# A change to a kernel

A Trainium2 kernel in raw Bass for eight cores. Each change is traced through the code before it is run; then its result is given, and at the end why.

## The inputs

From the reference program:

~~~python
D_MODEL = 1024
BATCH = 4
SEQ = 4096
DEPTH = 2
CHUNK = 64
Q_BLOCK = 128
EPS = 1e-6
N_A = DEPTH // 2
N_B = DEPTH - N_A
N_DENSE = (DEPTH + 1) // 2
N_MOE = DEPTH // 2
RET_QK_DIM = 256
RET_HEADS = D_MODEL // RET_QK_DIM
RET_V_DIM = 2 * RET_QK_DIM
RET_THETA = 10000.0
DIFF_HEAD_DIM = 64
DIFF_HEADS = D_MODEL // (2 * DIFF_HEAD_DIM)
DIFF_V_DIM = 2 * DIFF_HEAD_DIM
ROPE_THETA = 500000.0
ROPE_DIM = DIFF_HEAD_DIM // 4
FFN_DIM = 256 * math.ceil(8 * D_MODEL / 3 / 256)
N_EXPERTS = 8
TOP_K = 2
EXPERT_DIM = 7 * D_MODEL // 2
kernel_name = "yoco_retention_diffattn_moe"
def setup_inputs(seed: int = 0) -> dict:
    key = jax.random.key(seed)
    ks = jax.random.split(key, 24)
    D = D_MODEL
    def w(k, shape, fan_in):
        return jax.random.normal(k, shape, jnp.float32) * (fan_in ** -0.5)
    def gain(k, shape):
        return 1.0 + 0.01 * jax.random.normal(k, shape, jnp.float32)
    ret_in_cols = 2 * RET_HEADS * RET_QK_DIM + 2 * RET_HEADS * RET_V_DIM
    ret_v = RET_HEADS * RET_V_DIM
    diff_w = DIFF_HEADS * DIFF_V_DIM
    return {
        "x": jax.random.normal(ks[0], (BATCH, SEQ, D), jnp.float32),
        "ln_mix": gain(ks[1], (DEPTH, D)),
        "ln_ffn": gain(ks[2], (DEPTH, D)),
        "ret_w_in": w(ks[3], (N_A, D, ret_in_cols), D),
        "ret_w_o": w(ks[4], (N_A, ret_v, D), ret_v),
        "kv_norm": gain(ks[5], (D,)),
        "w_kv": w(ks[6], (D, DIFF_HEADS * 2 * DIFF_HEAD_DIM + diff_w), D),
        "diff_w_q": w(ks[7], (N_B, D, DIFF_HEADS * 2 * DIFF_HEAD_DIM), D),
        "lam_q1": 0.1 * jax.random.normal(ks[8], (N_B, DIFF_HEAD_DIM), jnp.float32),
        "lam_k1": 0.1 * jax.random.normal(ks[9], (N_B, DIFF_HEAD_DIM), jnp.float32),
        "lam_q2": 0.1 * jax.random.normal(ks[10], (N_B, DIFF_HEAD_DIM), jnp.float32),
        "lam_k2": 0.1 * jax.random.normal(ks[11], (N_B, DIFF_HEAD_DIM), jnp.float32),
        "diff_subln": gain(ks[12], (N_B, DIFF_V_DIM)),
        "diff_w_o": w(ks[13], (N_B, diff_w, D), diff_w),
        "ffn_w_gu": w(ks[14], (N_DENSE, D, 2 * FFN_DIM), D),
        "ffn_w_down": w(ks[15], (N_DENSE, FFN_DIM, D), FFN_DIM),
        "moe_router": w(ks[16], (N_MOE, D, N_EXPERTS), D),
        "moe_w_gu": w(ks[17], (N_MOE, N_EXPERTS, D, 2 * EXPERT_DIM), D),
        "moe_w_down": w(ks[18], (N_MOE, N_EXPERTS, EXPERT_DIM, D), EXPERT_DIM),
        "final_norm": gain(ks[19], (D,)),
    }
~~~

## The kernel

This version passes the check below. Parts that the changes do not touch are left out, as marked.

~~~python
import bisect
import math
from contextlib import ExitStack
import numpy as np
import concourse.bass as bass
import concourse.mybir as mybir
from concourse.bass_utils import run_bass_kernel_spmd
F32 = mybir.dt.float32
BF16 = mybir.dt.bfloat16
AF = mybir.ActivationFunctionType
ALU = mybir.AluOpType
ENGS = ("pe", "act", "dve", "pool", "sp")
D = 1024
S = 4096
NCORE = 8
EPS = 1e-6
# ... lines 17 to 22 stand in the diff
    def __init__(self, name=""):
        self.name = name
        self.w = None
        self.r = []
        self.dsem = None
        self.dcnt = 0
class KB:
    def __init__(self, nc, es):
        self.nc = nc
        self.es = es
        self.eng = {"pe": nc.tensor, "act": nc.scalar, "dve": nc.vector,
                    "pool": nc.gpsimd, "sp": nc.sync}
        self.sem = {e: es.enter_context(nc.semaphore("c_" + e)) for e in ENGS}
# ... lines 36 to 47 left out
    def sb(self, name, shape, dt, es=None):
        return (es or self.es).enter_context(self.nc.sbuf_tensor("s_" + name, list(shape), dt))
    def ps(self, name, shape, dt, es=None):
        return (es or self.es).enter_context(self.nc.psum_tensor("p_" + name, list(shape), dt))
    def dram(self, name, shape, dt, kind="Internal"):
        return self.nc.dram_tensor(name, list(shape), dt, kind=kind).ap()
    def _token_for(self, e, seq):
# ... lines 55 to 58 left out
        ins = self.last[e]
        assert ins is not None and self.seq[e] >= seq, (e, seq, self.seq[e])
        ins.then_inc(self.sem[e], 1)
# ... lines 62 to 66 left out
    def _wait(self, e, tok):
        if tok is None:
            return
        if tok[0] == "c":
# ... lines 71 to 80 left out
            self.eng[e].wait_ge(self.sem[e2], n)
# ... lines 82 to 88 left out
        else:
            _, sem, cnt, sid = tok
            if self.seen_d[e].get(sid, 0) >= cnt:
                return
            self.eng[e].wait_ge(sem, cnt)
            self.nwaits += 1
            self.seen_d[e][sid] = cnt
    def _deps(self, e, rd, wr):
        for r in rd:
            self._wait(e, r.w)
        for r in wr:
            self._wait(e, r.w)
            for t in r.r:
                self._wait(e, t)
    def op(self, e, fn, rd=(), wr=()):
        self._deps(e, rd, wr)
        ins = fn(self.eng[e])
        self.seq[e] += 1
        self.nops[e] += 1
        self.last[e] = ins
        self.snap_last[e] = dict(self.seen[e])
        tok = ("c", e, self.seq[e])
        for r in rd:
            r.r.append(tok)
        for r in wr:
# ... lines 114 to 127 stand in the diff
        for r in rd:
            r.r.append(tok)
        for r in wr:
# ... lines 131 to 136 stand in the diff
            if d.dcnt:
                self._wait(sp, ("d", d.dsem, d.dcnt, id(d)))
        for e in ENGS:
            if e != sp and self.seq[e] > 0:
                self._wait(sp, ("c", e, self.seq[e]))
        self.eng[sp].sem_inc(self.sem[sp], 1)
        self.nsig[sp] += 1
        self.seq[sp] += 1
# ... lines 145 to 148 left out
        for e in ENGS:
            if e == sp:
                continue
            self.eng[e].wait_ge(self.sem[sp], n)
# ... lines 153 to 159 left out
    def finish(self, out_regs):
        for d in out_regs:
            self._wait("sp", ("d", d.dsem, d.dcnt, id(d)))
class WStream:
    def __init__(self, k, specs, es, nbuf=3, pf=2, q="pool", name="wb"):
        self.k = k
        self.specs = specs
        self.nbuf = nbuf
        self.pf = pf
        self.q = q
        self.bufs = [k.sb("%s%d" % (name, i), [128, 8, 512], BF16, es) for i in range(nbuf)]
        self.regs = [Reg() for _ in range(nbuf)]
        self.issued = 0
        self.cur = 0
    def _issue(self, i):
        buf = self.bufs[i % self.nbuf]
        reg = self.regs[i % self.nbuf]
        for (kc0, c0, src, nk, ncols) in self.specs[i][1]:
            self.k.dma(self.q, buf[:, kc0:kc0 + nk, c0:c0 + ncols],
                       src.rearrange("(kc p) n -> p kc n", p=128), wr=[reg])
    def next(self, tag):
        i = self.cur
        assert self.specs[i][0] == tag, (self.specs[i][0], tag)
        lim = min(len(self.specs), i + 1 + self.pf)
        while self.issued < lim:
            self._issue(self.issued)
            self.issued += 1
        self.cur += 1
        return self.bufs[i % self.nbuf], self.regs[i % self.nbuf]
def host_consts():
# ... lines 190 to 198 left out
    cst = np.zeros((128, 32), np.float32)
# ... lines 200 to 202 left out
    for h in range(4):
# ... lines 204 to 209 left out
        nn = n[None, :]
        maskT[:, h, :] = np.where(nn >= m, g ** (-(m + 1.0)) / 16.0, 0.0)
        cds.append(float(g ** 128.0))
    cst[:, 12] = -0.5
    cst[:, 13] = EPS
    c["cst"] = cst
# ... lines 216 to 221 stand in the diff
def build_program(ntiles=8, phases="ABC", debug=False, limit=10**9):
    def stage(n):
        if n > limit:
            raise _Stop()
    nc = bass.Bass("TRN2", target_bir_lowering=False)
    HC = host_consts()
    cds = HC["cds"]
    declared = []
    def inp(name, shape, ph, dt=F32):
        if not (set(ph) & set(phases)):
            return None
        declared.append(name)
        return nc.dram_tensor(name, list(shape), dt, kind="ExternalInput").ap()
# ... lines 235 to 238 left out
    ret_w_o = inp("ret_w_o", [2048, D], "A")
    kv_norm = inp("kv_norm", [1, D], "A")
    w_kv = inp("w_kv", [D, 2048], "A")
    w_q = inp("diff_w_q", [D, D], "B")
    lam = inp("lam", [1, 256], "B")
    subln = inp("diff_subln", [1, 128], "B")
    w_do = inp("diff_w_o", [D, D], "B")
# ... lines 246 to 253 stand in the diff
    dcs = inp("dcs", [S, 128], "A")
    dcs_own = inp("dcs_own", [2048, 128], "B")
    cst_in = inp("cst", [128, 32], "ABC")
    maskT_in = inp("maskT", [128, 4, 128], "A")
    ident_in = inp("ident", [128, 128], "ABC")
    amask_in = inp("amask", [128, 2, 128], "B")
# ... lines 260 to 262 left out
    def scratch(name, shape, dt, prod, cons):
        if prod in phases:
            kind = "ExternalOutput" if debug else "Internal"
        elif cons in phases:
            kind = "ExternalInput"
            declared.append(name)
        else:
            return None
        return nc.dram_tensor(name, list(shape), dt, kind=kind).ap()
    x1s = scratch("x1s", [S, D], F32, "A", "B")
# ... lines 273 to 278 stand in the diff
        R_x1s = [Reg() for _ in range(8)]
        R_kTs = [Reg() for _ in range(8)]
        R_vs = [Reg() for _ in range(8)]
# ... lines 282 to 287 stand in the diff
        k.dma("pool", ident[:], ident_in[:, :], wr=[R_ident])
        PB = [k.ps("pb%d" % i, [128, 512], F32) for i in range(7)]
        R_PB = [Reg() for _ in range(7)]
        PT = k.ps("pt", [128, 1024], BF16); R_PT = Reg()
        def bcast_load(dst, src_row, reg, q="sp"):
            k.dma(q, dst, src_row.partition_broadcast(128), wr=[reg])
        def rmsnorm_to_hT(src_ap, R_src, gain, R_gain, hT_dst, R_hT, tmp, defer=False, sq_on_dve=False):
# ... lines 295 to 299 left out
            else:
                k.op("act", lambda e: e.activation(out=junk[:], in_=src_ap, func=AF.Square,
                                                   accum_out=ss[:, 0:1]), rd=[R_src], wr=[R_junk, R_ss])
# ... lines 303 to 319 left out
        if "A" in phases:
            with ExitStack() as pes:
              try:
                    specs = []
# ... lines 324 to 362 left out
                    actT = k.sb("actT", [128, 22, 512], BF16, pes); R_actT = Reg()
# ... lines 364 to 370 left out
                    on = k.sb("on", [128, 512], F32, pes); R_on = Reg()
# ... lines 372 to 486 left out
                                def f():
                                    if half == 0:
                                        stt[tag] = ws.next((tag, t, hd))
                                    if tag == "g" and half == 0:
                                        ktm_transposes()
                                    wb, R_w = stt[tag]
                                    for b in (0, 1) if half == 0 else (2, 3):
                                        bi = (b + (2 if tag == "g" else 0)) % 3
                                        P, R_P = PB[bi], R_PB[bi]
                                        for kc in range(8):
                                            k.op("pe", lambda e, b=b, kc=kc, P=P: e.matmul(P[:], lhsT=hT[:, kc, b * 128:(b + 1) * 128],
                                                                                           rhs=wb[:, kc, :], start=(kc == 0), stop=(kc == 7)),
                                                 rd=[R_w, R_hT[b]], wr=[R_P])
                                        k.op("act", lambda e, b=b, P=P: e.activation(out=dstt[:, b, :], in_=P[:], func=fn),
                                             rd=[R_P], wr=[R_d[b]])
# ... lines 502 to 701 left out
              k.barrier()
        if "B" in phases:
            with ExitStack() as pes:
              try:
# ... lines 706 to 727 left out
                for i in range(2):
# ... lines 729 to 731 left out
                    k.op("dve", lambda e, i=i: e.reduce_sum(out=bsm[:, 3 + i:4 + i], in_=lamt[:, i * 128:i * 128 + 64],
                                                            axis=mybir.AxisListType.X), rd=[R_lamt], wr=[R_bsm[3 + i]])
# ... lines 734 to 749 left out
                with ExitStack() as pes2:
                    specs = []
# ... lines 752 to 754 left out
                    ws = WStream(k, specs, pes2, name="wbB")
# ... lines 756 to 765 left out
                    tcomb2 = [k.sb("tcomb%d" % i, [128, 128], F32, pes2) for i in range(2)]; R_tcomb2 = [Reg(), Reg()]
                    osb2 = [k.sb("osb%d" % i, [128, 128], F32, pes2) for i in range(2)]; R_osb2 = [Reg(), Reg()]
                    bsm2 = [k.sb("bsm2_%d" % i, [128, 8], F32, pes2) for i in range(2)]
                    R_bsm2 = [[Reg() for _ in range(8)] for _ in range(2)]
                    ojunk = k.sb("ojunk", [128, 128], BF16, pes2); R_ojunk = Reg()
                    for i in range(2):
# ... lines 772 to 777 stand in the diff
                                             R_hT2[j // 4], btmps[j % 2], defer=True)
                    for b in range(4):
                        prep_front(b)()
                    for g in range(4):
                        k.dma("sp", dq[:], dcs_own[g * 512:(g + 1) * 512, :].rearrange("(b p) d -> p b d", p=128), wr=[R_dq])
                        backs = {}
                        kitem = 0
                        for nh in range(2):
                            wb, R_w = ws.next(("wq", g, nh))
                            for b in range(4):
                                j = 4 * g + b
                                P, R_P = PB[b], R_PB[b]
# ... lines 790 to 836 left out
                                kitem += 1
                    pend()
                    def load_head(h):
                        i = h % 2
                        k.dma("sp", KT[i][:], kTs[h, :, :], rd=R_kTs, wr=[R_KT[i]])
# ... lines 842 to 847 stand in the diff
                        jp = j % 2
                        for c in range(2):
                            pts, R_pts = PTs[c][jp], R_PTs[c][jp]
                            for g0 in range(0, nk, 4):
                                ng = min(4, nk - g0)
                                bk, R_bk = PB[sb_cnt[0] % 3], R_PB[sb_cnt[0] % 3]
# ... lines 854 to 908 left out
                    k.barrier()
                with ExitStack() as pes3:
# ... lines 911 to 931 left out
                    def b3_gemm(g):
                        xo, R_xo, aoT, R_aoT = xo2[g % 2], R_xo2[g % 2], aoT2[g % 2], R_aoT2[g % 2]
                        for nh in range(2):
                            wb, R_w = ws.next(("wdo", g, nh))
                            for b in range(4):
                                P, R_P = PB[b], R_PB[b]
# ... lines 938 to 949 left out
                        if g + 1 < 4:
                            b3_prep(g + 1)
                        b3_gemm(g)
              except _Stop:
                pass
# ... lines 955 to 1100 stand in the diff
        k.finish(outs)
        print("ops", k.nops, "waits", k.nwaits, "sig", k.nsig, "dsems", k.nsem)
# ... lines 1103 to 1108 stand in the diff
    f = lambda a: np.ascontiguousarray(np.asarray(a, np.float32))
    shared = {
        "ln_mix": f(inputs["ln_mix"]), "ln_ffn": f(inputs["ln_ffn"]),
        "ret_w_in": f(inputs["ret_w_in"][0]), "ret_w_o": f(inputs["ret_w_o"][0]),
        "kv_norm": f(inputs["kv_norm"]).reshape(1, D), "w_kv": f(inputs["w_kv"]),
        "diff_w_q": f(inputs["diff_w_q"][0]),
        "lam": np.concatenate([f(inputs["lam_q1"][0]), f(inputs["lam_k1"][0]),
# ... lines 1116 to 1124 stand in the diff
    diag = ((kq[:, None] // 64) <= (kq[None, :] // 64)).astype(np.float32)
    for c in range(NCORE):
        b, h = c // 2, c % 2
        m = dict(shared)
        m["x"] = np.ascontiguousarray(x[b])
        cst = HC["cst"].copy()
        cst[:, 14] = 1.0 if h == 0 else 0.0
# ... lines 1132 to 1158 left out
~~~

## The check

Each version is built for the chip and then run in the instruction-level simulator with its race detector on. The run must end, and the outputs must be finite and agree with the reference within bounds. A version can fail by a data race, a semaphore race, a deadlock, NaN or inf, wrong values, a read of memory that it has not written, or a refusal by the build. The simulator fills memory that was never written with NaN and refuses most reads of bytes that still belong to an earlier tile.

## Change 1, to the kernel above

~~~diff
--- before.py
+++ after.py
@@ -17,6 +17,12 @@
 FFN = 2816
 EXD = 3584
 NEXP = 8
+TS = 512
+NPASS = 15
+NSLOT = NPASS * TS
+NGU = EXD // 256
+NDN = EXD // 512
+NCH = NGU + NDN
 LAMBDA_INIT = 0.8 - 0.6 * math.exp(-0.3 * 1)
 class Reg:
     __slots__ = ("name", "w", "r", "dsem", "dcnt")
@@ -114,14 +120,19 @@
             r.w = tok
             r.r = []
         return ins
-    def dma(self, q, out, in_, rd=(), wr=(), **kw):
-        self._deps(q, rd, wr)
+    def _dma_deps(self, q, rd, wr, disjoint):
+        if disjoint and wr[0].w is not None and wr[0].w[0] == "d" and wr[0].w[3] == id(wr[0]):
+            self._deps(q, rd, wr[1:])
+            for t in wr[0].r:
+                self._wait(q, t)
+        else:
+            self._deps(q, rd, wr)
+    def _dma_done(self, ins, rd, wr):
         d = wr[0]
         if d.dsem is None:
             d.dsem = self.es.enter_context(self.nc.semaphore("d%d" % self.nsem))
             self.nsem += 1
             self.dma_regs.append(d)
-        ins = self.eng[q].dma_start(out=out, in_=in_, **kw)
         ins.then_inc(d.dsem, 16)
         d.dcnt += 16
         tok = ("d", d.dsem, d.dcnt, id(d))
@@ -131,6 +142,19 @@
             r.w = tok
             r.r = []
         return ins
+    def dma(self, q, out, in_, rd=(), wr=(), disjoint=False, **kw):
+        self._dma_deps(q, rd, wr, disjoint)
+        return self._dma_done(self.eng[q].dma_start(out=out, in_=in_, **kw), rd, wr)
+    def gather(self, out, in_, idx, rd=(), wr=(), disjoint=False):
+        self._dma_deps("pool", rd, wr, disjoint)
+        ins = self.eng["pool"].indirect_dma_start(
+            out=out, out_offset=None, in_=in_, in_offset=bass.IndirectOffsetOnAxis(ap=idx, axis=0))
+        return self._dma_done(ins, rd, wr)
+    def scatter(self, out, in_, idx, rd=(), wr=(), disjoint=False):
+        self._dma_deps("pool", rd, wr, disjoint)
+        ins = self.eng["pool"].indirect_dma_start(
+            out=out, out_offset=bass.IndirectOffsetOnAxis(ap=idx, axis=0), in_=in_, in_offset=None)
+        return self._dma_done(ins, rd, wr)
     def barrier(self):
         sp = "sp"
         for d in self.dma_regs:
@@ -216,6 +240,15 @@
     c["maskT"] = maskT
     c["cds"] = cds
     c["ident"] = np.eye(128, dtype=np.float32)
+    rc = np.zeros((128, 64), np.float32)
+    ex = np.arange(8)
+    rc[:, 0:8] = 8 - ex
+    rc[:, 8:16] = TS * ex
+    rc[:, 16:24] = (NEXP - 1) * TS - TS * ex
+    rc[:, 24:31] = np.arange(7)
+    rc[:, 32:53] = np.arange(NCH)[None, :] * 128 + np.arange(128)[:, None]
+    c["rcst"] = rc
+    c["utri"] = np.triu(np.ones((128, 128), np.float32), 1)
     return c
 class _Stop(Exception):
     pass
@@ -246,8 +279,9 @@
     ffn_gu = inp("ffn_w_gu", [D, 2 * FFN], "A")
     ffn_dn = inp("ffn_w_down", [FFN, D], "A")
     router = inp("moe_router", [D, NEXP], "C")
-    moe_gu = inp("moe_w_gu", [NEXP, D, 2 * EXD], "C")
-    moe_dn = inp("moe_w_down", [NEXP, EXD, D], "C")
+    moe_w = inp("moe_w", [NEXP * NCH * 128, 4096], "C")
+    rcst_in = inp("rcst", [128, 64], "C")
+    utri_in = inp("utri", [128, 128], "C")
     final_norm = inp("final_norm", [1, D], "C")
     rcos = inp("rcos", [128, S], "A")
     rsin = inp("rsin", [128, S], "A")
@@ -273,6 +307,8 @@
     kTs = scratch("kTs", [8, 128, S], BF16, "A", "B")
     vs = scratch("vs", [S, D], BF16, "A", "B")
     xbs = scratch("xbs", [2048, D], F32, "B", "C")
+    hs = nc.dram_tensor("hs", [NSLOT, D], BF16, kind="Internal").ap() if "C" in phases else None
+    ys = nc.dram_tensor("ys", [NSLOT, D], F32, kind="Internal").ap() if "C" in phases else None
     xown = nc.dram_tensor("xown", [2048, D], F32, kind="Internal").ap() if "B" in phases else None
     with ExitStack() as es:
         k = KB(nc, es)
@@ -282,6 +318,7 @@
         R_xbs = [Reg() for _ in range(4)]
         R_xown = [Reg() for _ in range(4)]
         R_out = Reg()
+        R_hs, R_ys, R_hz = Reg(), Reg(), Reg()
         cst = k.sb("cst", [128, 32], F32); R_cst = Reg()
         ident = k.sb("ident", [128, 128], BF16); R_ident = Reg()
         k.dma("sp", cst[:], cst_in[:, :], wr=[R_cst])
@@ -772,6 +809,8 @@
                         k.op("pool", lambda e, i=i: e.memset(VX[i][:, :, 128:129], 1.0), wr=[R_VX[i]])
                     pend = None
                     qc = 0
+                    zt = k.sb("zt", [128, D], BF16, pes2); R_zt = Reg()
+                    k.op("pool", lambda e: e.memset(zt[:], 0.0), wr=[R_zt])
                     def prep_front(j):
                         load_own_block(j, xsel2[j % 2][:], R_xsel2[j % 2])
                         return rmsnorm_to_hT(xsel2[j % 2][:], R_xsel2[j % 2], gain1[:], R_gain1, hT2[:, :, j * 128:(j + 1) * 128],
@@ -842,6 +881,9 @@
                         k.dma("sp", VX[i][:, :, 0:128], vs[:, h * 128:(h + 1) * 128].rearrange("(n p) d -> p n d", p=128),
                               rd=R_vs, wr=[R_VX[i]])
                     sb_cnt = [0]
+                    for z in range(4):
+                        k.dma("act", hs[z * 1920:(z + 1) * 1920, :].rearrange("(n p) d -> p n d", p=128),
+                              zt[:].unsqueeze(1).to_broadcast([128, 15, D]), rd=[R_zt], wr=[R_hz], disjoint=True)
                     def att_front(h, j):
                         hi = h % 2
                         nk = 2 * j + 2
@@ -955,146 +997,251 @@
               k.barrier()
         if "C" in phases:
             with ExitStack() as pes:
-              try:
-                xres = k.sb("xres", [128, 16, D], F32, pes); R_xres = [[Reg(), Reg()] for _ in range(16)]
-                hT3 = k.sb("hT3", [128, 8, 2048], BF16, pes); R_hT3 = [Reg() for _ in range(4)]
-                gates = k.sb("gates", [128, 16, 8], F32, pes); R_gates = Reg()
-                rw = k.sb("rw", [128, 8, 8], BF16, pes); R_rw = Reg()
-                actg = [k.sb("actg%d" % i, [128, 4, 2048], BF16, pes) for i in range(2)]; R_actg = [Reg(), Reg()]
-                sgc = [k.sb("sgc%d" % i, [128, 512], BF16, pes) for i in range(2)]; R_sgc = [Reg(), Reg()]
+                NB = 13
+                ring = [k.sb("wbC%d" % i, [128, 4096], BF16, pes) for i in range(NB)]; R_ring = [Reg() for _ in range(NB)]
+                big = k.sb("big", [128, 16 * D], BF16, pes); R_hn = [Reg() for _ in range(16)]
+                hn_all = big[:].rearrange("p (j d) -> p j d", d=D)
+                actT = big[:, 0:28 * TS].rearrange("p (f t) -> p f t", t=TS); R_actT = [Reg() for _ in range(28)]
+                hT3 = [k.sb("hT3%d" % i, [128, 8, TS], BF16, pes) for i in range(2)]
+                R_hT3 = [[Reg() for _ in range(4)] for _ in range(2)]
+                hgat = k.sb("hgat", [128, 4, D], BF16, pes); R_hgat = Reg()
+                yst = [k.sb("yst%d" % i, [128, D], F32, pes) for i in range(3)]
+                R_yst = [[Reg(), Reg()] for _ in range(3)]
+                xc = [k.sb("xc%d" % i, [128, D], F32, pes) for i in range(3)]; R_xc = [Reg() for _ in range(3)]
+                sgc = [k.sb("sgc%d" % i, [128, TS], BF16, pes) for i in range(2)]; R_sgc = [Reg(), Reg()]
                 gain2 = k.sb("gain2", [128, 2, D], F32, pes); R_gain2 = Reg()
                 cjunk = k.sb("cjunk", [128, D], BF16, pes); R_cjunk = Reg()
-                chn = k.sb("chn", [128, D], BF16, pes); R_chn = Reg()
-                csm = k.sb("csm", [128, 24], F32, pes); R_csm = [Reg() for _ in range(24)]
-                chn1 = k.sb("chn1", [128, D], BF16, pes)
-                csmb = k.sb("csmb", [128, 4], F32, pes)
-                ctmps = [(cjunk, R_cjunk, csm[:, 0:1], R_csm[0], csm[:, 1:2], R_csm[1], csm[:, 2:3], R_csm[2], chn, R_chn),
-                         (cjunk, Reg(), csmb[:, 0:1], Reg(), csmb[:, 1:2], Reg(), csmb[:, 2:3], Reg(), chn1, Reg())]
-                lg = k.sb("lg", [128, 8], F32, pes); R_lg = Reg()
-                ge = [k.sb("ge%d" % i, [128, 8], F32, pes) for i in range(4)]; R_ge = [Reg() for _ in range(4)]
-                ost = [k.sb("ost%d" % i, [128, D], F32, pes) for i in range(2)]; R_ost = [Reg(), Reg()]
-                tmpc = [k.sb("tmpc%d" % i, [128, 512], F32, pes) for i in range(2)]; R_tmpc = [Reg(), Reg()]
+                csm = k.sb("csm", [128, 64], F32, pes); R_csm = [[Reg() for _ in range(3)] for _ in range(4)]
+                rcst = k.sb("rcst", [128, 64], F32, pes); R_rcst = Reg()
+                utri = k.sb("utri", [128, 128], BF16, pes); R_utri = Reg()
+                ones = k.sb("ones", [128, 128], BF16, pes); R_ones = Reg()
+                rw = k.sb("rw", [128, 8, 8], BF16, pes); R_rw = Reg()
+                rt_ = [k.sb("rte%d" % i, [128, 16, 8], F32, pes) for i in range(6)]; R_rte = [Reg() for _ in range(6)]
+                oh = [k.sb("oh%d" % i, [128, 16, 8], F32, pes) for i in range(2)]; R_oh = [Reg(), Reg()]
+                ohm = k.sb("ohm", [128, 128], BF16, pes); R_ohm = Reg()
+                mx = [k.sb("mx%d" % i, [128, 16], F32, pes) for i in range(4)]; R_mx = [Reg() for _ in range(4)]
+                gat = k.sb("gat", [128, 2, 16], F32, pes); R_gat = Reg()
+                slf = k.sb("slf", [128, 2, 16], F32, pes); R_slf = Reg()
+                slu = k.sb("slu", [128, 2, 16], mybir.dt.uint32, pes); R_slu = Reg()
+                ov = [k.sb("ov%d" % i, [128, 8], F32, pes) for i in range(6)]; R_ov = [Reg() for _ in range(6)]
+                eq7 = k.sb("eq7", [128, 7, 8], F32, pes); R_eq7 = Reg()
+                ex7 = k.sb("ex7", [128, 7], F32, pes); R_ex7 = Reg()
+                wix = k.sb("wix", [128, 7, NCH], mybir.dt.uint32, pes); R_wix = Reg()
                 bcast_load(gain2[:, 0, :], ln_ffn[1:2, :], R_gain2)
                 bcast_load(gain2[:, 1, :], final_norm[0:1, :], R_gain2)
+                k.dma("sp", rcst[:], rcst_in[:, :], wr=[R_rcst])
+                k.dma("pool", utri[:], utri_in[:, :], wr=[R_utri])
                 k.dma("pool", rw[:], router.rearrange("(kc p) n -> p kc n", p=128), wr=[R_rw])
-                specs = []
-                for ex in range(NEXP):
-                    for fg in range(7):
-                        for i in range(2):
-                            f0 = (fg * 4 + 2 * i) * 128
-                            specs.append((("gu", ex, fg, i), [(0, 0, moe_gu[ex, :, f0:f0 + 256], 8, 256),
-                                                              (0, 256, moe_gu[ex, :, EXD + f0:EXD + f0 + 256], 8, 256)]))
-                        specs.append((("dn", ex, fg), [(0, 0, moe_dn[ex, fg * 512:(fg + 1) * 512, 0:512], 4, 512),
-                                                       (4, 0, moe_dn[ex, fg * 512:(fg + 1) * 512, 512:1024], 4, 512)]))
-                ws = WStream(k, specs, pes, nbuf=6, pf=3, name="wbC")
-                for g in range(4):
-                    k.dma("sp", xres[:, g * 4:(g + 1) * 4, :], xbs[g * 512:(g + 1) * 512, :].rearrange("(b p) d -> p b d", p=128),
-                          rd=[R_xbs[g]], wr=[r for b in range(4) for r in R_xres[g * 4 + b]])
+                k.op("pool", lambda e: e.memset(ones[:], 1.0), wr=[R_ones])
+                tiles = [(p, c) for p in range(NPASS) for c in range(NCH)]
+                wst = {"issued": 0, "cur": 0}
+                def issue_w(lim):
+                    while wst["issued"] < min(lim, len(tiles)):
+                        i = wst["issued"]
+                        p, c = tiles[i]
+                        if p < NEXP:
+                            r0 = (p * NCH + c) * 128
+                            k.dma("pool", ring[i % NB][:], moe_w[r0:r0 + 128, :], wr=[R_ring[i % NB]])
+                        else:
+                            k.gather(ring[i % NB][:], moe_w[:, :], wix[:, p - NEXP, c:c + 1], rd=[R_wix], wr=[R_ring[i % NB]])
+                        wst["issued"] += 1
+                def next_w(p, c):
+                    i = wst["cur"]
+                    assert tiles[i] == (p, c)
+                    issue_w(i + 4)
+                    wst["cur"] += 1
+                    return ring[i % NB], R_ring[i % NB]
+                def load_xc(j):
+                    k.dma("sp", xc[j % 3][:], xbs[j * 128:(j + 1) * 128, :], rd=[R_xbs[j // 4]], wr=[R_xc[j % 3]])
                 def c_front(j):
-                    return rmsnorm_to_hT(xres[:, j, :], R_xres[j][0], gain2[:, 0, :], R_gain2, hT3[:, :, j * 128:(j + 1) * 128],
-                                         R_hT3[j // 4], ctmps[j % 2], defer=True, sq_on_dve=(j % 2 == 1))
+                    s = 4 * (j % 4)
+                    R = R_csm[j % 4]
+                    tmp = (cjunk, R_cjunk, csm[:, s:s + 1], R[0], csm[:, s + 1:s + 2], R[1], csm[:, s + 2:s + 3], R[2],
+                           hn_all[:, j, :], R_hn[j])
+                    return rmsnorm_to_hT(xc[j % 3][:], R_xc[j % 3], gain2[:, 0, :], R_gain2,
+                                         hT3[j % 2][:, :, 0:128], R_hT3[j % 2][0], tmp, defer=True, sq_on_dve=(j % 2 == 1))
+                load_xc(0)
+                load_xc(1)
                 c_back = c_front(0)
                 for j in range(16):
+                    if j + 2 < 16:
+                        load_xc(j + 2)
                     nxt_back = c_front(j + 1) if j + 1 < 16 else None
                     c_back()
                     c_back = nxt_back
-                    Pl, R_Pl = PB[0], R_PB[0]
                     for kc in range(8):
-                        k.op("pe", lambda e, kc=kc, j=j: e.matmul(Pl[:, 0:8], lhsT=hT3[:, kc, j * 128:(j + 1) * 128], rhs=rw[:, kc, :],
-                                                                  start=(kc == 0), stop=(kc == 7)),
-                             rd=[R_hT3[j // 4], R_rw], wr=[R_Pl])
-                    k.op("act", lambda e: e.activation(out=lg[:], in_=Pl[:, 0:8], func=AF.Copy), rd=[R_Pl], wr=[R_lg])
-                    k.op("dve", lambda e: e.reduce_max(out=csm[:, 3:4], in_=lg[:], axis=mybir.AxisListType.X), rd=[R_lg], wr=[R_csm[3]])
-                    k.op("dve", lambda e: e.tensor_scalar(out=ge[0][:], in0=lg[:], scalar1=csm[:, 3:4], scalar2=None, op0=ALU.is_equal),
-                         rd=[R_lg, R_csm[3]], wr=[R_ge[0]])
-                    k.op("dve", lambda e: e.scalar_tensor_tensor(out=ge[1][:], in0=ge[0][:], scalar=-1e30, in1=lg[:],
-                                                                 op0=ALU.mult, op1=ALU.add), rd=[R_ge[0], R_lg], wr=[R_ge[1]])
-                    k.op("dve", lambda e: e.reduce_max(out=csm[:, 4:5], in_=ge[1][:], axis=mybir.AxisListType.X), rd=[R_ge[1]], wr=[R_csm[4]])
-                    k.op("dve", lambda e: e.tensor_scalar(out=ge[2][:], in0=ge[1][:], scalar1=csm[:, 4:5], scalar2=None, op0=ALU.is_equal),
-                         rd=[R_ge[1], R_csm[4]], wr=[R_ge[2]])
-                    k.op("dve", lambda e: e.tensor_tensor(out=csm[:, 5:6], in0=csm[:, 4:5], in1=csm[:, 3:4], op=ALU.subtract),
-                         rd=[R_csm[3], R_csm[4]], wr=[R_csm[5]])
-                    k.op("act", lambda e: e.activation(out=csm[:, 6:7], in_=csm[:, 5:6], func=AF.Sigmoid), rd=[R_csm[5]], wr=[R_csm[6]])
-                    k.op("dve", lambda e: e.tensor_scalar(out=csm[:, 7:8], in0=csm[:, 6:7], scalar1=-1.0, scalar2=1.0,
-                                                          op0=ALU.mult, op1=ALU.add), rd=[R_csm[6]], wr=[R_csm[7]])
-                    k.op("dve", lambda e: e.tensor_scalar(out=ge[3][:], in0=ge[0][:], scalar1=csm[:, 7:8], scalar2=None, op0=ALU.mult),
-                         rd=[R_ge[0], R_csm[7]], wr=[R_ge[3]])
-                    k.op("dve", lambda e, j=j: e.scalar_tensor_tensor(out=gates[:, j, :], in0=ge[2][:], scalar=csm[:, 6:7], in1=ge[3][:],
-                                                                     op0=ALU.mult, op1=ALU.add),
-                         rd=[R_ge[2], R_ge[3], R_csm[6]], wr=[R_gates])
-                stage(30)
+                        k.op("pe", lambda e, kc=kc, j=j: e.matmul(PB[0][:, j * 8:(j + 1) * 8], lhsT=hT3[j % 2][:, kc, 0:128],
+                                                                  rhs=rw[:, kc, :], start=(kc == 0), stop=(kc == 7)),
+                             rd=[R_hT3[j % 2][0], R_rw], wr=[R_PB[0]])
+                issue_w(NB)
+                def b3(ap, n=16):
+                    return ap.unsqueeze(2).to_broadcast([128, n, 8])
+                def b2(ap):
+                    return ap.unsqueeze(1).to_broadcast([128, 16, 8])
+                def dv(fn, rd, wr):
+                    k.op("dve", fn, rd=rd, wr=wr)
+                AX = mybir.AxisListType.X
+                lg, t1, t2, t3, t4, t5 = rt_
+                R_lg, R_t1, R_t2, R_t3, R_t4, R_t5 = R_rte
+                fl = lambda t: t[:].rearrange("p j e -> p (j e)")
+                dv(lambda e: e.tensor_copy(out=fl(lg), in_=PB[0][:, 0:128]), [R_PB[0]], [R_lg])
+                def pick(src_, R_src, m, R_m, o, R_o):
+                    dv(lambda e: e.reduce_max(out=m[:], in_=src_[:], axis=AX), [R_src], [R_m])
+                    dv(lambda e: e.tensor_tensor(out=t1[:], in0=src_[:], in1=b3(m[:]), op=ALU.is_equal), [R_src, R_m], [R_t1])
+                    dv(lambda e: e.tensor_tensor(out=t1[:], in0=t1[:], in1=b2(rcst[:, 0:8]), op=ALU.mult), [R_t1, R_rcst], [R_t1])
+                    dv(lambda e: e.reduce_max(out=mx[2][:], in_=t1[:], axis=AX), [R_t1], [R_mx[2]])
+                    dv(lambda e: e.tensor_tensor(out=o[:], in0=t1[:], in1=b3(mx[2][:]), op=ALU.is_equal), [R_t1, R_mx[2]], [R_o])
+                pick(lg, R_lg, mx[0], R_mx[0], oh[0], R_oh[0])
+                dv(lambda e: e.scalar_tensor_tensor(out=fl(t2), in0=fl(oh[0]), scalar=-1e30, in1=fl(lg), op0=ALU.mult, op1=ALU.add),
+                   [R_oh[0], R_lg], [R_t2])
+                pick(t2, R_t2, mx[1], R_mx[1], oh[1], R_oh[1])
+                dv(lambda e: e.tensor_tensor(out=ohm[:], in0=fl(oh[0]), in1=fl(oh[1]), op=ALU.add), R_oh, [R_ohm])
+                k.op("pe", lambda e: e.matmul(PB[1][:, 0:128], lhsT=utri[:], rhs=ohm[:], start=True, stop=True),
+                     rd=[R_utri, R_ohm], wr=[R_PB[1]])
+                k.op("pe", lambda e: e.matmul(PB[2][:, 0:128], lhsT=ones[:], rhs=ohm[:], start=True, stop=True),
+                     rd=[R_ones, R_ohm], wr=[R_PB[2]])
+                dv(lambda e: e.tensor_tensor(out=mx[3][:], in0=mx[1][:], in1=mx[0][:], op=ALU.subtract), [R_mx[0], R_mx[1]], [R_mx[3]])
+                k.op("act", lambda e: e.activation(out=gat[:, 1, :], in_=mx[3][:], func=AF.Sigmoid), rd=[R_mx[3]], wr=[R_gat])
+                dv(lambda e: e.tensor_scalar(out=gat[:, 0, :], in0=gat[:, 1, :], scalar1=-1.0, scalar2=1.0, op0=ALU.mult, op1=ALU.add),
+                   [R_gat], [R_gat])
+                dv(lambda e: e.tensor_copy(out=fl(t2), in_=PB[2][:, 0:128]), [R_PB[2]], [R_t2])
+                a_, R_a, b_, R_b = t2, R_t2, t3, R_t3
+                for i, s in enumerate((1, 2, 4, 8)):
+                    dst, R_dst = (b_, R_b) if i % 2 == 0 else (t4, R_t4)
+                    dv(lambda e, a_=a_, dst=dst, s=s: e.tensor_tensor(out=dst[:, s:16, :], in0=a_[:, s:16, :], in1=a_[:, 0:16 - s, :],
+                                                                      op=ALU.add), [R_a], [R_dst])
+                    dv(lambda e, a_=a_, dst=dst, s=s: e.tensor_copy(out=dst[:, 0:s, :], in_=a_[:, 0:s, :]), [R_a], [R_dst])
+                    a_, R_a = dst, R_dst
+                inc, R_inc = a_, R_a
+                dv(lambda e: e.tensor_tensor(out=fl(t5), in0=fl(inc), in1=fl(t2), op=ALU.subtract), [R_inc, R_t2], [R_t5])
+                dv(lambda e: e.tensor_tensor(out=fl(t5), in0=PB[1][:, 0:128], in1=fl(t5), op=ALU.add), [R_PB[1], R_t5], [R_t5])
+                n_ = inc[:, 15, :]
+                dv(lambda e: e.tensor_scalar(out=ov[0][:], in0=n_, scalar1=float(TS), scalar2=None, op0=ALU.is_gt), [R_inc], [R_ov[0]])
+                for m in (2, 3):
+                    dv(lambda e, m=m: e.scalar_tensor_tensor(out=ov[0][:], in0=n_, scalar=float(m * TS), in1=ov[0][:],
+                                                             op0=ALU.is_gt, op1=ALU.add), [R_inc, R_ov[0]], [R_ov[0]])
+                a_, R_a = ov[0], R_ov[0]
+                for i, s in enumerate((1, 2, 4)):
+                    dst, R_dst = ov[1 + i], R_ov[1 + i]
+                    dv(lambda e, a_=a_, dst=dst, s=s: e.tensor_tensor(out=dst[:, s:8], in0=a_[:, s:8], in1=a_[:, 0:8 - s], op=ALU.add),
+                       [R_a], [R_dst])
+                    dv(lambda e, a_=a_, dst=dst, s=s: e.tensor_copy(out=dst[:, 0:s], in_=a_[:, 0:s]), [R_a], [R_dst])
+                    a_, R_a = dst, R_dst
+                oinc, R_oinc = a_, R_a
+                dv(lambda e: e.tensor_tensor(out=ov[4][:], in0=oinc[:], in1=ov[0][:], op=ALU.subtract), [R_oinc, R_ov[0]], [R_ov[4]])
+                dv(lambda e: e.scalar_tensor_tensor(out=ov[5][:], in0=ov[4][:], scalar=float(TS), in1=rcst[:, 16:24], op0=ALU.mult, op1=ALU.add),
+                   [R_ov[4], R_rcst], [R_ov[5]])
+                dv(lambda e: e.tensor_scalar(out=fl(t1), in0=fl(t5), scalar1=float(TS), scalar2=None, op0=ALU.is_ge), [R_t5], [R_t1])
+                dv(lambda e: e.tensor_tensor(out=t1[:], in0=t1[:], in1=b2(ov[5][:]), op=ALU.mult), [R_t1, R_ov[5]], [R_t1])
+                dv(lambda e: e.tensor_tensor(out=t5[:], in0=t5[:], in1=b2(rcst[:, 8:16]), op=ALU.add), [R_t5, R_rcst], [R_t5])
+                dv(lambda e: e.tensor_tensor(out=fl(t5), in0=fl(t5), in1=fl(t1), op=ALU.add), [R_t5, R_t1], [R_t5])
+                for i in range(2):
+                    dv(lambda e, i=i: e.tensor_tensor(out=fl(t1), in0=fl(oh[i]), in1=fl(t5), op=ALU.mult), [R_oh[i], R_t5], [R_t1])
+                    dv(lambda e, i=i: e.reduce_sum(out=slf[:, i, :], in_=t1[:], axis=AX), [R_t1], [R_slf])
+                dv(lambda e: e.tensor_copy(out=slu[:], in_=slf[:]), [R_slf], [R_slu])
+                dv(lambda e: e.tensor_tensor(out=eq7[:], in0=oinc[:].unsqueeze(1).to_broadcast([128, 7, 8]), in1=b3(rcst[:, 24:31], 7),
+                                             op=ALU.is_le), [R_oinc, R_rcst], [R_eq7])
+                dv(lambda e: e.reduce_sum(out=ex7[:], in_=eq7[:], axis=AX), [R_eq7], [R_ex7])
+                dv(lambda e: e.tensor_scalar(out=ex7[:], in0=ex7[:], scalar1=float(NEXP - 1), scalar2=float(NCH * 128), op0=ALU.min, op1=ALU.mult),
+                   [R_ex7], [R_ex7])
+                dv(lambda e: e.tensor_tensor(out=wix[:], in0=ex7[:].unsqueeze(2).to_broadcast([128, 7, NCH]),
+                                             in1=rcst[:, 32:32 + NCH].unsqueeze(1).to_broadcast([128, 7, NCH]), op=ALU.add),
+                   [R_ex7, R_rcst], [R_wix])
+                for j in range(16):
+                    for i in range(2):
+                        k.scatter(hs[:, :], hn_all[:, j, :], slu[:, i, j:j + 1], rd=[R_hn[j], R_slu, R_hz], wr=[R_hs],
+                                  disjoint=(j + i > 0))
+                def load_h(p):
+                    k.dma("sp", hgat[:], hs[p * TS:(p + 1) * TS, :].rearrange("(b p) d -> p b d", p=128), rd=[R_hs, R_hz], wr=[R_hgat])
+                def turn_h(p, b):
+                    for c in range(8):
+                        k.op("pe", lambda e, c=c: e.transpose(out=PT[:, c * 128:(c + 1) * 128], in_=hgat[:, b, c * 128:(c + 1) * 128],
+                                                              identity=ident[:]), rd=[R_hgat, R_ident], wr=[R_PT])
+                    k.op("act", lambda e: e.activation(out=hT3[p % 2][:, :, b * 128:(b + 1) * 128],
+                                                       in_=PT[:].rearrange("p (c t) -> p c t", c=8), func=AF.Copy),
+                         rd=[R_PT], wr=[R_hT3[p % 2][b]])
+                load_h(0)
+                for b in range(4):
+                    turn_h(0, b)
                 gcnt = 0
-                dcnt = [0]
-                pending = []
-                def make_down_units(ex, ab, R_ab, wd, R_wd):
-                    units = []
-                    for b in range(16):
+                dcnt = 0
+                for p in range(NPASS):
+                    if p + 1 < NPASS:
+                        load_h(p + 1)
+                    hTp, R_hTp = hT3[p % 2], R_hT3[p % 2]
+                    for c in range(NGU):
+                        wb, R_w = next_w(p, c)
+                        for fi in range(2):
+                            pp = gcnt % 2
+                            gcnt += 1
+                            Pg, R_Pg = PB[3 + 2 * pp], R_PB[3 + 2 * pp]
+                            Pu, R_Pu = PB[4 + 2 * pp], R_PB[4 + 2 * pp]
+                            for P, R_P, c0 in ((Pg, R_Pg, fi * 128), (Pu, R_Pu, 256 + fi * 128)):
+                                for kc in range(8):
+                                    k.op("pe", lambda e, kc=kc, P=P, c0=c0: e.matmul(
+                                        P[:], lhsT=wb[:, kc * 512 + c0:kc * 512 + c0 + 128], rhs=hTp[:, kc, :],
+                                        start=(kc == 0), stop=(kc == 7)), rd=[R_w] + R_hTp, wr=[R_P])
+                            k.op("act", lambda e: e.activation(out=sgc[pp][:], in_=Pg[:], func=AF.Silu), rd=[R_Pg], wr=[R_sgc[pp]])
+                            fc = 2 * c + fi
+                            first = [R_hn[j] for j in range(16)] if p == 0 and fc == 0 else []
+                            k.op("dve", lambda e: e.tensor_tensor(out=actT[:, fc, :], in0=Pu[:], in1=sgc[pp][:], op=ALU.mult),
+                                 rd=[R_Pu, R_sgc[pp]], wr=[R_actT[fc]] + first)
+                        if p + 1 < NPASS and 6 <= c < 10:
+                            turn_h(p + 1, c - 6)
+                    wd = [next_w(p, NGU + i) for i in range(NDN)]
+                    for b in range(4):
+                        yt, R_yt = yst[dcnt % 3], R_yst[dcnt % 3]
                         for nh in range(2):
-                            def unit(b=b, nh=nh):
-                                P, R_P = PB[dcnt[0] % 3], R_PB[dcnt[0] % 3]
-                                dcnt[0] += 1
-                                for fcl in range(4):
-                                    k.op("pe", lambda e, fcl=fcl: e.matmul(P[:], lhsT=ab[:, fcl, b * 128:(b + 1) * 128],
-                                                                           rhs=wd[:, nh * 4 + fcl, :], start=(fcl == 0), stop=(fcl == 3)),
-                                         rd=[R_wd, R_ab], wr=[R_P])
-                                k.op("dve", lambda e: e.scalar_tensor_tensor(
-                                    out=xres[:, b, nh * 512:(nh + 1) * 512], in0=P[:], scalar=gates[:, b, ex:ex + 1],
-                                    in1=xres[:, b, nh * 512:(nh + 1) * 512], op0=ALU.mult, op1=ALU.add),
-                                    rd=[R_P, R_gates, R_xres[b][nh]], wr=[R_xres[b][nh]])
-                            units.append(unit)
-                    return units
-                for ex in range(NEXP):
-                    for fg in range(7):
-                        ab, R_ab = actg[(ex * 7 + fg) % 2], R_actg[(ex * 7 + fg) % 2]
-                        for i in range(2):
-                            wb, R_w = ws.next(("gu", ex, fg, i))
-                            for fi in range(2):
-                                fcl = 2 * i + fi
-                                for q in range(4):
-                                    pp = gcnt % 2
-                                    gcnt += 1
-                                    Pg, R_Pg = PB[3 + 2 * pp], R_PB[3 + 2 * pp]
-                                    Pu, R_Pu = PB[4 + 2 * pp], R_PB[4 + 2 * pp]
-                                    for P, R_P, c0 in ((Pg, R_Pg, fi * 128), (Pu, R_Pu, 256 + fi * 128)):
-                                        for kc in range(8):
-                                            k.op("pe", lambda e, kc=kc, P=P, c0=c0, wb=wb, q=q:
-                                                 e.matmul(P[:], lhsT=wb[:, kc, c0:c0 + 128], rhs=hT3[:, kc, q * 512:(q + 1) * 512],
-                                                          start=(kc == 0), stop=(kc == 7)),
-                                                 rd=[R_w, R_hT3[q]], wr=[R_P])
-                                    k.op("act", lambda e, pp=pp, Pg=Pg: e.activation(out=sgc[pp][:], in_=Pg[:], func=AF.Silu),
-                                         rd=[R_Pg], wr=[R_sgc[pp]])
-                                    k.op("dve", lambda e, pp=pp, Pu=Pu, fcl=fcl, q=q, ab=ab:
-                                         e.tensor_tensor(out=ab[:, fcl, q * 512:(q + 1) * 512], in0=Pu[:], in1=sgc[pp][:], op=ALU.mult),
-                                         rd=[R_Pu, R_sgc[pp]], wr=[R_ab])
-                                    for _ in range(2):
-                                        if pending:
-                                            pending.pop(0)()
-                        wd, R_wd = ws.next(("dn", ex, fg))
-                        assert not pending
-                        pending = make_down_units(ex, ab, R_ab, wd, R_wd)
-                    stage(31 + ex)
-                def final_norm(j):
-                    o_t, R_o = ost[j % 2], R_ost[j % 2]
-                    k.op("act", lambda e: e.activation(out=cjunk[:], in_=xres[:, j, :], func=AF.Square, accum_out=csm[:, 8:9]),
-                         rd=R_xres[j], wr=[R_cjunk, R_csm[8]])
-                    k.op("dve", lambda e: e.tensor_scalar(out=csm[:, 9:10], in0=csm[:, 8:9], scalar1=1.0 / D, scalar2=EPS,
-                                                          op0=ALU.mult, op1=ALU.add), rd=[R_csm[8]], wr=[R_csm[9]])
-                    k.op("pool", lambda e: e.tensor_tensor(out=csm[:, 10:11], in0=csm[:, 9:10], in1=cst[:, 12:13], op=ALU.pow),
-                         rd=[R_csm[9], R_cst], wr=[R_csm[10]])
-                    k.op("dve", lambda e: e.scalar_tensor_tensor(out=o_t[:], in0=xres[:, j, :], scalar=csm[:, 10:11],
+                            P, R_P = PB[(2 * dcnt + nh) % 3], R_PB[(2 * dcnt + nh) % 3]
+                            for fc in range(28):
+                                wt, R_wt = wd[fc // 4]
+                                o0 = (fc % 4) * D + nh * 512
+                                k.op("pe", lambda e, fc=fc, wt=wt, o0=o0: e.matmul(
+                                    P[:], lhsT=actT[:, fc, b * 128:(b + 1) * 128], rhs=wt[:, o0:o0 + 512],
+                                    start=(fc == 0), stop=(fc == 27)), rd=[R_wt, R_actT[fc]], wr=[R_P])
+                            if nh == 0:
+                                k.op("act", lambda e: e.activation(out=yt[:, 0:512], in_=P[:], func=AF.Copy), rd=[R_P], wr=[R_yt[0]])
+                            else:
+                                k.op("dve", lambda e: e.tensor_copy(out=yt[:, 512:1024], in_=P[:]), rd=[R_P], wr=[R_yt[1]])
+                        k.dma("sp", ys[p * TS + b * 128:p * TS + (b + 1) * 128, :], yt[:], rd=R_yt, wr=[R_ys], disjoint=True)
+                        dcnt += 1
+                NY = 6
+                yv = [ring[i][:].bitcast(F32) for i in range(NY)]
+                R_yv = [[Reg(), Reg()] for _ in range(NY)]
+                def get_y(j):
+                    if j < NY:
+                        k._deps("pool", (), [R_ring[j]])
+                    for i in range(2):
+                        k.gather(yv[j % NY][:, i * D:(i + 1) * D], ys[:, :], slu[:, i, j:j + 1], rd=[R_ys, R_slu], wr=[R_yv[j % NY][i]])
+                for j in range(4):
+                    get_y(j)
+                load_xc(0)
+                load_xc(1)
+                for j in range(16):
+                    if j + 4 < 16:
+                        get_y(j + 4)
+                    if j + 2 < 16:
+                        load_xc(j + 2)
+                    o_t, R_o = yst[j % 3], R_yst[j % 3]
+                    yj, R_yj = yv[j % NY], R_yv[j % NY]
+                    xj, R_xj = xc[j % 3], R_xc[j % 3]
+                    s = 4 * (j % 4)
+                    R = R_csm[j % 4]
+                    for i in range(2):
+                        k.op("dve", lambda e, i=i: e.scalar_tensor_tensor(out=xj[:], in0=yj[:, i * D:(i + 1) * D], scalar=gat[:, i, j:j + 1],
+                                                                          in1=xj[:], op0=ALU.mult, op1=ALU.add),
+                             rd=[R_yj[i], R_gat, R_xj], wr=[R_xj])
+                    k.op("act", lambda e: e.activation(out=cjunk[:], in_=xj[:], func=AF.Square, accum_out=csm[:, s:s + 1]),
+                         rd=[R_xj], wr=[R_cjunk, R[0]])
+                    k.op("dve", lambda e: e.tensor_scalar(out=csm[:, s + 1:s + 2], in0=csm[:, s:s + 1], scalar1=1.0 / D, scalar2=EPS,
+                                                          op0=ALU.mult, op1=ALU.add), rd=[R[0]], wr=[R[1]])
+                    k.op("pool", lambda e: e.tensor_tensor(out=csm[:, s + 2:s + 3], in0=csm[:, s + 1:s + 2], in1=cst[:, 12:13], op=ALU.pow),
+                         rd=[R[1], R_cst], wr=[R[2]])
+                    k.op("dve", lambda e: e.scalar_tensor_tensor(out=o_t[:], in0=xj[:], scalar=csm[:, s + 2:s + 3],
                                                                  in1=gain2[:, 1, :], op0=ALU.mult, op1=ALU.mult),
-                         rd=R_xres[j] + [R_csm[10], R_gain2], wr=[R_o])
-                    k.dma("sp", out[j * 128:(j + 1) * 128, :], o_t[:], rd=[R_o], wr=[R_out])
-                assert len(pending) == 32
-                for j in range(16):
-                    pending.pop(0)()
-                    pending.pop(0)()
-                    if j >= 1:
-                        final_norm(j - 1)
-                final_norm(15)
-              except _Stop:
-                pass
-              k.barrier()
+                         rd=[R_xj, R[2], R_gain2], wr=R_o)
+                    k.dma("sp", out[j * 128:(j + 1) * 128, :], o_t[:], rd=R_o, wr=[R_out], disjoint=True)
+                k.barrier()
         outs = [R_out] if R_out.dsem is not None else []
         if debug:
             outs += [r for r in (R_x1s + R_kTs + R_vs + R_xbs) if r.dsem is not None]
@@ -1103,6 +1250,13 @@
     _DECL[id(nc)] = list(declared)
     return nc
 _DECL = {}
+def lay_out_experts(gu, dn):
+    w = np.empty((NEXP, NCH, 128, 4096), np.float32)
+    v = w[:, :NGU].reshape(NEXP, NGU, 128, 8, 2, 256)
+    v[:] = gu.reshape(NEXP, 8, 128, 2, NGU, 256).transpose(0, 4, 2, 1, 3, 5)
+    v = w[:, NGU:].reshape(NEXP, NDN, 128, 4, D)
+    v[:] = dn.reshape(NEXP, NDN, 4, 128, D).transpose(0, 1, 3, 2, 4)
+    return w.reshape(NEXP * NCH * 128, 4096)
 def make_in_maps(inputs):
     HC = host_consts()
     x = np.asarray(inputs["x"], np.float32)
@@ -1116,9 +1270,10 @@
                                f(inputs["lam_q2"][0]), f(inputs["lam_k2"][0])]).reshape(1, 256),
         "diff_subln": f(inputs["diff_subln"]).reshape(1, 128), "diff_w_o": f(inputs["diff_w_o"][0]),
         "ffn_w_gu": f(inputs["ffn_w_gu"][0]), "ffn_w_down": f(inputs["ffn_w_down"][0]),
-        "moe_router": f(inputs["moe_router"][0]), "moe_w_gu": f(inputs["moe_w_gu"][0]),
-        "moe_w_down": f(inputs["moe_w_down"][0]), "final_norm": f(inputs["final_norm"]).reshape(1, D),
+        "moe_router": f(inputs["moe_router"][0]),
+        "moe_w": lay_out_experts(f(inputs["moe_w_gu"][0]), f(inputs["moe_w_down"][0])), "final_norm": f(inputs["final_norm"]).reshape(1, D),
         "rcos": HC["rcos"], "rsin": HC["rsin"], "dcs": HC["dcs"], "maskT": HC["maskT"], "ident": HC["ident"],
+        "rcst": HC["rcst"], "utri": HC["utri"],
     }
     maps = []
     kq = np.arange(128)
~~~

### Trace

1. The diff in order.
- Constants: TS=512, NPASS=15, NSLOT=7680, NGU=14, NDN=7, NCH=21.
- `dma` is split into `_dma_deps` and `_dma_done`; a `disjoint` flag, `gather` and `scatter` are new.
- Host: `rcst`, `utri`. Inputs: `moe_w` [21504, 4096] replaces two weight tensors.
- DRAM: `hs` bf16 and `ys` F32, 7680 rows each. Regs `R_hs`, `R_ys`, `R_hz`.
- Phase B: `zt` and four zeroing DMAs on act.
- Phase C is rewritten: 13-slot ring, `big` shared by `hn_all` and `actT`, routing on dve, 32 scatters, 15 passes, gathers, final norm.
- Host: `lay_out_experts`.

2. Space, in bytes per partition. ring 106496, big 32768, hT3 16384, hgat 8192, yst 12288, xc 12288, sgc 2048, gain2 8192, cjunk 2048: 200704. csm, rcst, utri, ones 1024; rw 128; rte 3072; oh 1024; ohm and mx 512; gat, slf, slu 384; ov 192; eq7 224; ex7 28; wix 588: 207880. With cst 128 and ident 256 it is 208264. The Trainium skill's SBUF page gives about 208 KiB, so it fits with about 4,600 left, before small padding. PSUM stays at seven banks plus PT.

3. Zeroing. 4*1920 = 7680 rows, 1920 = 15*128, and the source [128,15,1024] matches. `zt` is written by pool before act reads it through `R_zt`. The barrier closing pes2 waits for each `dma_regs` count, so `zt` outlives its readers. Scatters carry `R_hz` in rd, and even the disjoint path runs `_deps` over rd. Closed.

4. Routing numbers. Ties are resolved by weights 8..1, giving one expert per pick. The prefix runs t2→t3→t4→t3→t4, so `inc` is t4 and t2 survives for the subtraction. Position in expert e is below 2048. First 512 go to 512e+pos; later ones to pos+3584+512*excl, starting at 4096+512*excl. Overflow passes total less than 4096/512 = 8, hence at most 7, which matches p = 8..14. Pass q takes the count of `oinc <= q` as expert. The largest weight index is 7*2688+2560+127 = 21503, the last row. Values are exact in fp32. Could two scatters hit one row? The strict-upper matmul plus block prefix gives distinct positions, so no.

5. Operands. `t5` addition reads PB[1] and one SBUF tensor: only one PSUM input. Router groups use separate columns of PB[0], one group at a time; clearing bits keeps finished data. Casting DMAs are issued from pool, as the DMA page requires. Pool computes only on SBUF.

6. Ring. Prefill covers tiles 0..12, all pass 0, so `wix` is not needed. Inside pass base, the last `next_w` of the down set has i = base+20 and issues up to base+23, slot of base+10, whose matmuls are already recorded. Tile base+27 takes the slot of base+14, issued only in the next pass, after the down matmuls. The seven held down tiles stay intact.

7. `big` reuse. At p=0, fc=0, `first` puts all 16 `R_hn` in wr. Their readers include scatter tokens 16, 32, ..., 512 on one semaphore with up to 32 DMAs in flight. Are these intermediate waits dangerous? The dve op waits first for `R_Pu`; that matmul follows the hgat load, which sp issued only after `R_hs` reached 512. All increments have landed, so these waits add nothing.

8. hT3 and hgat. `load_h(p+1)` waits for the transposes of p; `turn_h(p+1)` at c=6..9 writes the other half, last read in pass p-1. Both are carried by regs.

9. The `ys` store: `k.dma("sp", ys[...], yt[:], rd=R_yt, wr=[R_ys], disjoint=True)`. The first call finds w None. The second finds w = ("d", sem, 16, id), so it takes the disjoint branch: `_deps(q, rd, wr[1:])` plus readers of `R_ys`, of which there are none. sp does not wait for store 0. Store 1 gives token 32, store 2 token 48, all on the same `d.dsem`, each `then_inc(d.dsem, 16)`.

10. Who waits for a middle value? `_dma_done` appends the token to each half of `R_yt`. At dcnt=3, yst[0] is reused: act's `activation(out=yt[:, 0:512])` has wr=[R_yt[0]], whose reader is token 16, and emits `wait_ge(sem, 16)`. dve does the same for the upper half. Store 1 depended only on yst[1], store 2 only on yst[2]; both were issued without waiting for store 0. Does another line order store 0 before them? PB banks rotate by PE and act/dve tokens, not by stores, and `R_ys` has no reader until `get_y`. Nothing does.

11. Value by hand. The DMA page says each store adds to its semaphore from up to 16 engines independently, that completion is not FIFO per issuing engine, and that two in-flight DMAs on one semaphore let "≥16(k+1)" pass before DMA k has landed. With 15 increments of store 0, and 1 of store 1, the value is 16 and act overwrites yst[0] while store 0 still reads it. A middle trip, dcnt=30, waits for 448 (store 27's token) with stores 28 and 29 possibly outstanding. At dcnt=3 only timing, roughly a group of 56 matmuls per block, separates the stores; no wait does.

12. Final norm shares a semaphore the same way: `out` stores are disjoint on `R_out`, and at j=3 dve waits for 16 before rewriting yst[0] with stores 1 and 2 able to be in flight. The old form waited for `R_out.w` before each store, so such sharing did not arise; the flag removed that wait.

13. Gathers. `get_y` waits for the full `R_ys` count, 960, sound for data. Each `R_yv` has its own semaphore and non-disjoint waits; the first six also take `R_ring[j]` dependencies. xc loads are separate regs.

14. Weighing. Routing, ring reuse and space close. The open fault is the `R_ys` wait at dcnt=3, which increments of different stores can meet, on code that always executes. A detector of semaphore races would be expected to report it before any damaged bytes appear, since timing usually hides the overwrite. The doubt left is whether stores from one queue are treated as ordered.

Verdict before the run: it fails with a semaphore race (chance of passing: 24 in 100).

### Result

The version failed with a semaphore race.

~~~text
SemaphoreRace: Activation (I-44093) waits for semaphore $191 d86 >= 16, which can be met by SP (I-43933) (incremented it to 16) and also by SP (I-44062) (incremented it to 48): on hardware the wait may pass after either.
~~~

## Why change 1 failed

Another version passed the same check. Against the failing version (the hunks that bear on the fault; one other is left out):

~~~diff
--- before.py
+++ after.py
@@ -317,8 +317,8 @@
         R_vs = [Reg() for _ in range(8)]
         R_xbs = [Reg() for _ in range(4)]
         R_xown = [Reg() for _ in range(4)]
-        R_out = Reg()
-        R_hs, R_ys, R_hz = Reg(), Reg(), Reg()
+        R_out = [Reg() for _ in range(3)]
+        R_hs, R_hz = Reg(), Reg()
         cst = k.sb("cst", [128, 32], F32); R_cst = Reg()
         ident = k.sb("ident", [128, 128], BF16); R_ident = Reg()
         k.dma("sp", cst[:], cst_in[:, :], wr=[R_cst])
@@ -1007,6 +1007,7 @@
                 hgat = k.sb("hgat", [128, 4, D], BF16, pes); R_hgat = Reg()
                 yst = [k.sb("yst%d" % i, [128, D], F32, pes) for i in range(3)]
                 R_yst = [[Reg(), Reg()] for _ in range(3)]
+                R_ysd = [Reg() for _ in range(3)]
                 xc = [k.sb("xc%d" % i, [128, D], F32, pes) for i in range(3)]; R_xc = [Reg() for _ in range(3)]
                 sgc = [k.sb("sgc%d" % i, [128, TS], BF16, pes) for i in range(2)]; R_sgc = [Reg(), Reg()]
                 gain2 = k.sb("gain2", [128, 2, D], F32, pes); R_gain2 = Reg()
@@ -1203,7 +1204,7 @@
                                 k.op("act", lambda e: e.activation(out=yt[:, 0:512], in_=P[:], func=AF.Copy), rd=[R_P], wr=[R_yt[0]])
                             else:
                                 k.op("dve", lambda e: e.tensor_copy(out=yt[:, 512:1024], in_=P[:]), rd=[R_P], wr=[R_yt[1]])
-                        k.dma("sp", ys[p * TS + b * 128:p * TS + (b + 1) * 128, :], yt[:], rd=R_yt, wr=[R_ys], disjoint=True)
+                        k.dma("sp", ys[p * TS + b * 128:p * TS + (b + 1) * 128, :], yt[:], rd=R_yt, wr=[R_ysd[dcnt % 3]])
                         dcnt += 1
                 NY = 6
                 yv = [ring[i][:].bitcast(F32) for i in range(NY)]
@@ -1212,7 +1213,7 @@
                     if j < NY:
                         k._deps("pool", (), [R_ring[j]])
                     for i in range(2):
-                        k.gather(yv[j % NY][:, i * D:(i + 1) * D], ys[:, :], slu[:, i, j:j + 1], rd=[R_ys, R_slu], wr=[R_yv[j % NY][i]])
+                        k.gather(yv[j % NY][:, i * D:(i + 1) * D], ys[:, :], slu[:, i, j:j + 1], rd=R_ysd + [R_slu], wr=[R_yv[j % NY][i]])
                 for j in range(4):
                     get_y(j)
                 load_xc(0)
@@ -1240,9 +1241,9 @@
                     k.op("dve", lambda e: e.scalar_tensor_tensor(out=o_t[:], in0=xj[:], scalar=csm[:, s + 2:s + 3],
                                                                  in1=gain2[:, 1, :], op0=ALU.mult, op1=ALU.mult),
                          rd=[R_xj, R[2], R_gain2], wr=R_o)
-                    k.dma("sp", out[j * 128:(j + 1) * 128, :], o_t[:], rd=R_o, wr=[R_out], disjoint=True)
+                    k.dma("sp", out[j * 128:(j + 1) * 128, :], o_t[:], rd=R_o, wr=[R_out[j % 3]])
                 k.barrier()
-        outs = [R_out] if R_out.dsem is not None else []
+        outs = [r for r in R_out if r.dsem is not None]
         if debug:
             outs += [r for r in (R_x1s + R_kTs + R_vs + R_xbs) if r.dsem is not None]
         k.finish(outs)
~~~

The store `k.dma("sp", ys[...], yt[:], rd=R_yt, wr=[R_ys], disjoint=True)` uses the one semaphore of `R_ys` for every block. With `disjoint`, `_dma_deps` skips the wait for `R_ys.w`, so stores 0, 1 and 2 (tokens 16, 32, 48) can all be in flight. At dcnt=3 the write `yt[:, 0:512]` on act reuses yst[0] and waits for token 16. The message's Activation wait for 16, with SP increments to 16 and 48, fits stores 0 and 2, since each store adds 16. Only the ys stores fit, because in the final norm yst is written by dve.

The deciding rule is in the Trainium skill's DMA page: up to 16 engines post their increments independently, and two in-flight DMAs on one semaphore can meet a wait before the first has landed. The message states the same for this wait.

The repair creates `R_ysd`, stores with `wr=[R_ysd[dcnt % 3]]` and no `disjoint`, and lets the gathers read all of `R_ysd`. Each semaphore then has one store outstanding: store 3 is issued only after act and dve have waited for 16. This cures the fault.

A chip could be harmed: act may overwrite yst[0] while store 0 still reads it, putting wrong rows in ys. How often timing would hide that was not run.

The trace in hindsight. The forecast was right. Steps 9 to 11 decided it: the disjoint branch, tokens 16, 32, 48 on one semaphore, and the intermediate wait at dcnt=3. Recounted: 208264 bytes with about 4,600 left, last weight row 21503, token 448 for store 27 at dcnt=30, and 960 for 60 stores. Step 12's `R_out` sharing is absent from the passing version, which stores to `R_out[j % 3]` without `disjoint`. Step 3 leans on a barrier only partly printed. The result settles step 14's doubt: being issued from one SP queue does not order the increments of different stores across the DMA engines.

To carry over. When a flag drops the wait between DMAs that share a semaphore, list every wait on that semaphore for less than the full count of all DMAs issued, including waits made when a source buffer is reused. Each needs either one outstanding DMA per semaphore or another line that orders the rest.
